# A change to a kernel

A Trainium2 kernel in Tile for eight cores. Each change is traced through the code before it is run; then its result is given, and at the end why.

## The inputs

From the reference program:

~~~python
D_MODEL = 2048
BATCH = 1
SEQ = 512
DEPTH = 2
CHUNK = 64
N_MEM = 256
N_A_LAYERS = DEPTH // 2
N_B_LAYERS = DEPTH - N_A_LAYERS
D_RNN = 3 * D_MODEL // 4
RNN_BLOCK = 128
N_RNN_BLOCKS = D_RNN // RNN_BLOCK
CONV_WIDTH = 4
LRU_C = 8.0
SB_HEAD_DIM = 128
D_SB = 3 * D_MODEL // 4
N_SB_HEADS = D_SB // SB_HEAD_DIM
N_MEM_HEADS = 4
MEM_HEAD_DIM = 128
D_MEM = N_MEM_HEADS * MEM_HEAD_DIM
D_MIX = D_RNN + D_MEM
Q_BLOCK = 128
EPS = 1e-6
kernel_name = "yoco_rglru_stickbreaking_memory_trunk"
_drawn_inputs = setup_float32
def setup_float32(seed: int = 0) -> dict:
    key = jax.random.key(0)
    ks = jax.random.split(key, 24)
    f32 = jnp.float32
    def normal(k, shape, scale):
        return jax.random.normal(k, shape, f32) * scale
    def gain(k, shape):
        return 1.0 + 0.02 * jax.random.normal(k, shape, f32)
    a_pow = jax.random.uniform(ks[13], (N_A_LAYERS, D_RNN), f32, 0.9, 0.999)
    s = a_pow ** (1.0 / LRU_C)
    lru_lambda = jnp.log(s) - jnp.log1p(-s)
    return {
        "x": normal(ks[0], (BATCH, SEQ, D_MODEL), 1.0),
        "mem": normal(ks[1], (BATCH, N_MEM, D_MODEL), 1.0),
        "mem_norm": gain(ks[2], (D_MODEL,)),
        "w_mem_kv": normal(ks[3], (DEPTH, D_MODEL, 2 * D_MEM), D_MODEL ** -0.5),
        "norm_a": gain(ks[4], (N_A_LAYERS, D_MODEL)),
        "w_in_a": normal(ks[5], (N_A_LAYERS, D_MODEL, 2 * D_RNN + 2 * D_MEM), D_MODEL ** -0.5),
        "conv_w": normal(ks[6], (N_A_LAYERS, CONV_WIDTH, D_RNN), CONV_WIDTH ** -0.5),
        "conv_b": normal(ks[7], (N_A_LAYERS, D_RNN), 0.01),
        "w_rec_gate": normal(ks[8], (N_A_LAYERS, N_RNN_BLOCKS, RNN_BLOCK, RNN_BLOCK), RNN_BLOCK ** -0.5),
        "b_rec_gate": normal(ks[9], (N_A_LAYERS, D_RNN), 0.01),
        "w_in_gate": normal(ks[10], (N_A_LAYERS, N_RNN_BLOCKS, RNN_BLOCK, RNN_BLOCK), RNN_BLOCK ** -0.5),
        "b_in_gate": normal(ks[11], (N_A_LAYERS, D_RNN), 0.01),
        "lru_lambda": lru_lambda,
        "w_out_a": normal(ks[12], (N_A_LAYERS, D_MIX, D_MODEL), D_MIX ** -0.5),
        "kv_norm": gain(ks[14], (D_MODEL,)),
        "w_kv": normal(ks[15], (D_MODEL, 2 * D_SB), D_MODEL ** -0.5),
        "norm_b": gain(ks[16], (N_B_LAYERS, D_MODEL)),
        "w_in_b": normal(ks[17], (N_B_LAYERS, D_MODEL, 2 * D_SB + 2 * D_MEM), D_MODEL ** -0.5),
        "w_out_b": normal(ks[18], (N_B_LAYERS, D_SB + D_MEM, D_MODEL), (D_SB + D_MEM) ** -0.5),
        "final_norm": gain(ks[19], (D_MODEL,)),
    }
def setup_float32(seed=0):
    import zlib
    import numpy as np
    out = dict(_drawn_inputs(seed))
    spreads = {}
    factors = {'mem_norm': 8.0,
     'norm_a': 6.601,
     'b_rec_gate': 8.0,
     'b_in_gate': 8.0,
     'kv_norm': 8.0,
     'norm_b': 8.0,
     'final_norm': 2.916}
    for name, (base, spread) in spreads.items():
        noise = np.random.default_rng([zlib.crc32(name.encode()), seed]).standard_normal(out[name].shape)
        drawn = base * np.exp(spread * noise) if base else spread * noise
        out[name] = __import__('jax').numpy.asarray(drawn.astype(out[name].dtype))
    for name, factor in factors.items():
        out[name] = (out[name] * factor).astype(out[name].dtype)
    return out
def setup_inputs():
    return {k: jnp.asarray(v).astype(jnp.bfloat16) for k, v in setup_float32(0).items()}
~~~

## The kernel

This version passes the check below.

~~~python
import ml_dtypes
import numpy as np
import concourse.bass as bass
import concourse.tile as tile
from concourse import mybir
BF = mybir.dt.bfloat16
F32 = mybir.dt.float32
H = mybir.dt.float16
ALU = mybir.AluOpType
AF = mybir.ActivationFunctionType
AX = mybir.AxisListType
D = 2048
EPS = 1e-6
SCALE = 128 ** -0.5
ALL8 = ("core_a", "core_b", "hbm")
CH = [(0, 256), (256, 256)]
GRP = [[0, 1], [2], [3]]
def input_shard_spec():
    return {
        "w_mem_kv": ("core_a", None, ("core_b", "hbm")),
        "w_out_a": (None, None, ALL8),
        "w_out_b": (None, None, ALL8),
        "final_norm": (ALL8,),
    }
def kernel(tc, ins, outs):
    nc = tc.nc
    with (
        tc.sbuf_pool(name="per", bufs=1) as per,
        tc.sbuf_pool(name="wk", bufs=2) as wk,
        tc.psum_pool(name="ps", bufs=2) as ps,
    ):
        E = mybir.EngineType
        with tc.manual_schedule(engines={E.PE, E.Activation, E.DVE, E.Pool, E.SP}):
            body(tc, nc, ins, outs[0], per, wk, ps)
def run(g):
    for _ in g:
        pass
class Weaver:
    def __init__(self):
        self.bgs = []
    def spawn(self, g):
        self.bgs.append([g, 0])
    def step(self, b):
        if callable(b[1]):
            assert b[1]()
            b[1] = 0
        n = next(b[0], None)
        if n is None:
            self.bgs.remove(b)
            return False
        b[1] = n if callable(n) else b[1] + n
        return True
    def tick(self, w):
        for b in list(self.bgs):
            if callable(b[1]):
                if not b[1]():
                    continue
                b[1] = 0
            b[1] -= w
            while not callable(b[1]) and b[1] <= 0 and self.step(b):
                pass
    def join(self, g):
        for b in list(self.bgs):
            if b[0] is g:
                while self.step(b):
                    pass
    def main(self, g):
        for w in g:
            self.tick(w)
def hook(g, n, fn):
    for i, w in enumerate(g):
        yield w
        if i + 1 == n:
            fn()
def body(tc, nc, ins, out, per, wk, ps):
    V, S, G, PE = nc.vector, nc.scalar, nc.gpsimd, nc.tensor
    def P(shape, dt, name):
        return per.tile(shape, dt, name=name)
    def acc(name):
        return ps.tile([128, 2, 256], F32, name=name, tag="acc", bufs=2)
    def misc(shape, dt, name):
        return ps.tile(shape, dt, name=name, tag="misc", bufs=2)
    def obank(name):
        return ps.tile([128, 2, 128], F32, name=name, tag="oo", bufs=2)
    def tp(shape, name, dt=H):
        return ps.tile(shape, dt, name=name, tag="tp", bufs=2)
    pid = nc.sync.partition_id()
    hi = pid // 6
    off_x = nc.sync.snap(pid * 256 + hi * 1536)
    off_g = nc.sync.snap(pid * 256 + hi * 512 + 1536)
    off_k = nc.sync.snap(pid % 6 * 256)
    off_v = nc.sync.snap(off_k + 1536)
    off_b = nc.sync.snap(pid % 6 * 2)
    off_d = nc.sync.snap(pid * 256)
    off_s = nc.sync.snap(pid * 128)
    par = PE.snap(PE.partition_id() % 2)
    eye = np.eye(128, dtype=np.float32)
    later = np.where(np.arange(128)[None, :] >= np.arange(128)[:, None], -1e20, 0.0)
    cbt = nc.inline_tensor(np.concatenate([eye, later], axis=1).astype(ml_dtypes.bfloat16), "cbt")
    sel = np.zeros((8, 128, 4), np.float32)
    for r in range(8):
        rec = 1.0 if r < 6 else 0.0
        sel[r, :, 0] = -rec / 16.0
        sel[r, :, 1] = (1.0 - rec) * 0.5
        sel[r, :, 2] = rec * -0.5
    selt = nc.inline_tensor(sel.reshape(1024, 4), "selt")
    consts = P([128, 256], BF, "consts")
    zeros = P([128, 256], BF, "zeros")
    V.memset(zeros[:], 0.0)
    warmed = []
    def warm(n):
        warmed.append(n)
        w = misc([128, 256], F32, f"warm{len(warmed)}")
        for _ in range(n):
            PE.matmul(w[:], lhsT=zeros[:, 0:128], rhs=zeros[:], start=True, stop=True)
    S.dma_start(out=consts[:], in_=cbt[:, :])
    ident, nmask = consts[:, 0:128], consts[:, 128:256]
    selc = P([128, 4], F32, "selc")
    def nat(name):
        return wk.tile([128, D], BF, name=name, tag="nat", bufs=4)
    def W(name):
        return P([128, 16, 256], BF, name)
    def kview(ap):
        return ap.rearrange("(k p) n -> p k n", p=128)
    last = []
    def load(dst, src):
        i = nc.sync.dma_start(out=dst, in_=src)
        if len(last) >= 4:
            tc.add_manual_dep(i.ins, last[-4].ins.name,
                              mybir.DependencyInfo(mybir.DependencyClass.Sync, mybir.DependencyReason.DATA),
                              reason="keep the DMA queues short")
        last.append(i)
    def load_w(w, view, step=4):
        for k in range(0, 16, step):
            load(w[:, k:k + step, :], view[:, k:k + step, :])
    def load_t(t, view):
        for j in range(2):
            load(t[:, 1024 * j:1024 * j + 1024], view[:, 1024 * j:1024 * j + 1024])
    xf, mf = ins["x"][0], ins["mem"][0]
    wmk = wk.tile([128, 16, 256], BF, name="wmk", tag="wmk", bufs=1)
    wax, wag, woa = W("wax"), W("wag"), W("woa")
    raw = {n: W(n) for n in ("wkk", "wkv", "wbq", "wbg")}
    wkk, wkv, wbq, wbg = (raw[n][:].bitcast(H) for n in ("wkk", "wkv", "wbq", "wbg"))
    xo = P([128, 4, 256], BF, "xo")
    wri = P([128, 2, 2, 128], BF, "wri")
    fg = P([128, 256], BF, "fg")
    pt = P([32, 128], BF, "pt")
    ptb = P([48, 128], BF, "ptb")
    own = wk.tile([128, D], BF, name="own", tag="tr")
    ssq = P([128, 2], F32, "ssq")
    dmp = wk.tile([128, D], BF, name="dmp", tag="tr")
    def gain_rows(dst, n):
        v = ins[n][0] if len(ins[n].shape) == 2 else ins[n][:]
        S.dma_start(out=dst, in_=v.rearrange("(k p) -> k p", p=128))
    gain_rows(pt[16:32, :], "mem_norm")
    gain_rows(pt[0:16, :], "norm_a")
    mt = [nat(f"mt{i}") for i in range(2)]
    xt = [nat(f"xt{i}") for i in range(2)]
    wmv = kview(ins["w_mem_kv"][0])
    wia = kview(ins["w_in_a"][0])
    load(mt[0][:, 0:1024], mf[0:128, 0:1024])
    load(mt[1][:, 0:1024], mf[128:256, 0:1024])
    load(own[0:64, :], xf[bass.ds(nc.sync.snap(pid * 64), 64), :])
    load(own[64:96, :], mf[bass.ds(nc.sync.snap(pid * 32), 32), :])
    load(mt[0][:, 1024:2048], mf[0:128, 1024:2048])
    load(mt[1][:, 1024:2048], mf[128:256, 1024:2048])
    S.activation(dmp[0:96, 0:1024], own[0:96, 0:1024], AF.Square, accum_out=ssq[0:96, 0:1])
    off_ks = S.snap(S.partition_id() % 6 * 256)
    for u in range(2):
        S.dma_start(out=ptb[32 + 4 * u:36 + 4 * u, :], in_=ins["conv_w"][0, :, bass.ds(off_ks + 128 * u, 128)])
    row = 40
    for n in ["conv_b", "b_rec_gate", "b_in_gate", "lru_lambda"]:
        S.dma_start(out=ptb[row:row + 2, :],
                    in_=ins[n][0, bass.ds(off_ks, 256)].rearrange("(u p) -> u p", u=2))
        row += 2
    gain_rows(ptb[0:16, :], "kv_norm")
    gain_rows(ptb[16:32, :], "norm_b")
    load_w(wmk, wmv)
    for i in range(2):
        load_t(xt[i], xf[128 * i:128 * i + 128, :])
    load_w(wax, wia[:, :, bass.ds(off_x, 256)])
    nc.sync.dma_start(out=selc[:], in_=selt[bass.ds(off_s, 128), :])
    nc.sync.dma_start(out=wri[:, 0], in_=ins["w_rec_gate"][0, bass.ds(off_b, 2)].rearrange("u p n -> p u n"))
    nc.sync.dma_start(out=wri[:, 1], in_=ins["w_in_gate"][0, bass.ds(off_b, 2)].rearrange("u p n -> p u n"))
    for i in range(2, 4):
        xt.append(nat(f"xt{i}"))
        load_t(xt[i], xf[128 * i:128 * i + 128, :])
    load_w(wag, wia[:, :, bass.ds(off_g, 256)])
    kvv = kview(ins["w_kv"][:, :])
    wib = kview(ins["w_in_b"][0])
    load_w(raw["wkk"], kvv[:, :, bass.ds(off_k, 256)])
    load_w(woa, kview(ins["w_out_a"][0]))
    load(xo[:], xf[:, bass.ds(off_d, 256)].rearrange("(a p) n -> p a n", p=128))
    load_w(raw["wbq"], wib[:, :, bass.ds(off_x, 256)])
    load_w(raw["wkv"], kvv[:, :, bass.ds(off_v, 256)])
    load_w(raw["wbg"], wib[:, :, bass.ds(off_g, 256)])
    load(fg[:], ins["final_norm"][:].partition_broadcast(128))
    identh = P([128, 128], H, "identh")
    ident32 = P([128, 128], F32, "ident32")
    ones32 = P([128, 128], F32, "ones32")
    ones1 = P([128, 1], BF, "ones1")
    mhalf = P([128, 2], F32, "mhalf")
    V.memset(ones32[:], 1.0)
    V.memset(ones1[:], 1.0)
    V.memset(mhalf[:], -0.5)
    V.tensor_copy(out=ident32[:], in_=ident)
    V.tensor_copy(out=identh[:], in_=ident)
    GA, GM, GK, GB, CW, CB, BR, LAM = 0, 16, 32, 48, 64, 72, 74, 78
    prm = P([128, 128], F32, "prm")
    def gains():
        t = tp([128, 32], "prm_ps", BF)
        PE.transpose(t[:], pt[:], ident[0:32, 0:32])
        V.tensor_copy(out=prm[:, 0:32], in_=t[:])
    hb = P([128, 4], F32, "hb")
    lam = prm[:, LAM:LAM + 2]
    la1, la2, sp = P([128, 2], F32, "la1"), P([128, 2], F32, "la2"), P([128, 2], F32, "sp")
    c1, c2 = P([128, 2], F32, "c1"), P([128, 2], F32, "c2")
    cdg = P([128, 8, 128], BF, "cdg")
    def lru_params():
        t = tp([128, 48], "prm_ps2", BF)
        PE.transpose(t[:], ptb[:], ident[0:48, 0:48])
        V.tensor_copy(out=prm[:, 32:80], in_=t[:])
        S.activation(la1[:], lam, AF.Abs)
        S.activation(la2[:], la1[:], AF.Exp, scale=-1.0)
        S.activation(la1[:], la2[:], AF.Ln, bias=1.0)
        S.activation(la2[:], la2[:], AF.Tanh)
        V.tensor_scalar(hb[:], prm[:, BR:BR + 4], 0.5, None, op0=ALU.mult)
        V.tensor_scalar(sp[:], lam, -1.0, 0.0, op0=ALU.mult, op1=ALU.max)
        for i in range(8):
            V.tensor_scalar(cdg[:, i, :], ident, prm[:, CW + i:CW + i + 1], None, op0=ALU.mult)
        V.tensor_add(sp[:], sp[:], la1[:])
        V.tensor_scalar(c1[:], sp[:], -8.0, None, op0=ALU.mult)
        V.tensor_scalar(c2[:], sp[:], -4.0, None, op0=ALU.mult)
    kvall = P([128, 8, 512], H, "kvall")
    yall = [P([128, 8, 2 * n], H, f"yall{c}") for c, (_, n) in enumerate(CH)]
    hall = [P([128, 8, 2 * n + 2 * (n // 128)], H, f"hall{c}") for c, (_, n) in enumerate(CH)]
    rall = P([128, 8, 96], F32, "rall")
    shared = [rall, kvall] + yall + hall
    def half(t, g):
        f = t[:].rearrange("p r n -> p (r n)")
        w = t.shape[1] * t.shape[2] // 2
        return f[:, w * g:w * g + w].rearrange("p (r n) -> p r n", r=8)
    ydst = [yall[0][:], half(yall[1], 0), half(yall[1], 1)]
    fdst = [hall[0][:], half(hall[1], 0), half(hall[1], 1)]
    def split(dst, src):
        d = dst.rearrange("p (t s) -> p t s", s=2)
        V.tensor_scalar(d[:, :, 0], src, 1.0 / D, None, op0=ALU.mult)
        V.scalar_tensor_tensor(d[:, :, 1], src, 1.0 / D, d[:, :, 0], op0=ALU.mult, op1=ALU.subtract)
    def rstd_of(ssq, n, name, scale=1.0):
        ms = wk.tile([128, 2], F32, name=f"ms_{name}", tag="ms")
        rs = P([128, 2], F32, f"rs_{name}")
        V.tensor_scalar(ms[:, 0:n], ssq, scale, EPS, op0=ALU.mult, op1=ALU.add)
        G.tensor_tensor(rs[:, 0:n], ms[:, 0:n], mhalf[:, 0:n], op=ALU.pow)
        return rs
    def rows(rs, nt, name):
        dg = wk.tile([128, 2, 128], F32, name=f"dg{name}", tag="sq")
        rp = misc([128, 256], F32, f"rp{name}")
        for t in range(nt):
            V.tensor_scalar(dg[:, t, :], ident32[:], rs[:, t:t + 1], None, op0=ALU.mult)
            PE.matmul(rp[:, 128 * t:128 * t + 128], lhsT=ones32[:], rhs=dg[:, t, :], start=True, stop=True)
        R = wk.tile([128, 256], F32, name=f"R{name}", tag="R")
        S.activation(R[:, 0:128 * nt], rp[:, 0:128 * nt], AF.Copy)
        return R
    def transposes(tiles, gain, dst, name):
        for k0 in range(0, 16, 4):
            t = ps.tile([128, 4, 256], BF, name=f"tp_{name}{k0}", tag="oo" if k0 % 8 and name != "x1" else "tp", bufs=2)
            for k in range(4):
                for i in range(2):
                    PE.transpose(t[:, k, 128 * i:128 * i + 128],
                                 tiles[i][:, 128 * (k0 + k):128 * (k0 + k) + 128], ident)
                yield 1
            for k in range(4):
                gcol = prm[:, gain + k0 + k:gain + k0 + k + 1]
                if k0 % 8:
                    S.activation(dst[:, k0 + k, :], t[:, k, :], AF.Copy, scale=gcol)
                else:
                    V.tensor_scalar(dst[:, k0 + k, :], t[:, k, :], gcol, None, op0=ALU.mult)
    def proj(a, w, src, n):
        for u in range(2):
            for k in range(16):
                PE.matmul(a[:, u, 0:n], lhsT=w[:, k, 128 * u:128 * u + 128], rhs=src(k),
                          start=(k == 0), stop=(k == 15))
                yield 1
    def mem_scores(qs, layer, name, tag):
        sc = []
        for u in range(2):
            s = ps.tile([128, 2, 256], F32, name=f"ms_{name}{u}", tag=tag, bufs=2)
            for t in range(2):
                PE.matmul(s[:, t, :], lhsT=qs[u][:, 128 * t:128 * t + 128],
                          rhs=kvall[:, bass.ds(par + 4 * layer, 1), 256 * u:256 * u + 256].rearrange("p a n -> p (a n)"),
                          start=True, stop=True)
            mx = wk.tile([128, 2], F32, name=f"mx_{name}{u}", tag="mx")
            V.tensor_reduce(mx[:], s[:], axis=AX.X, op=ALU.max)
            V.tensor_scalar(mx[:], mx[:], -SCALE, None, op0=ALU.mult)
            sc.append((s, mx))
        return sc
    def mem_exp(smx, name):
        s, mx = smx
        p = wk.tile([128, 2, 256], H, name=f"p_{name}", tag="p")
        l = wk.tile([128, 2], F32, name=f"l_{name}", tag="l")
        for t in range(2):
            S.activation(p[:, t, :], s[:, t, :], AF.Exp, bias=mx[:, t:t + 1], scale=SCALE, accum_out=l[:, t:t + 1])
        return p, l
    def mem_norm(p, l):
        V.reciprocal(l[:], l[:])
        for t in range(2):
            V.tensor_scalar(p[:, t, :], p[:, t, :], l[:, t:t + 1], None, op0=ALU.mult)
    def mem_flip(p, name):
        pT = tp([128, 2, 256], f"pT_{name}")
        for t in range(2):
            for m in range(2):
                PE.transpose(pT[:, m, 128 * t:128 * t + 128], p[:, t, 128 * m:128 * m + 128], identh)
        pTs = wk.tile([128, 2, 256], H, name=f"pTs_{name}", tag="pTs")
        V.tensor_copy(out=pTs[:], in_=pT[:])
        return pTs
    with tc.collective(
        replica_groups=[list(range(8))], shared_outs=[t[:] for t in shared], sems=6 + 2 * len(GRP)
    ) as cc:
        free = list(cc.sems)
        def gather(dst, src):
            s = free.pop(0)
            inc = cc.remote_dma_broadcast_einops(dst, src, remote_sem=s, repeat="R p f -> S p R f")
            return lambda: cc.wait_inc(s, inc, acquire=[dst])
        mT = wk.tile([128, 16, 256], H, name="mT", tag="uT")
        V.scalar_tensor_tensor(dmp[0:96, 1024:D], own[0:96, 1024:D], 1.0, own[0:96, 1024:D],
                               op0=ALU.mult, op1=ALU.mult, accum_out=ssq[0:96, 1:2])
        ms0, rs0 = P([128, 1], F32, "ms0"), P([128, 1], F32, "rs0")
        V.tensor_add(ms0[0:96, :], ssq[0:96, 0:1], ssq[0:96, 1:2])
        V.tensor_scalar(ms0[0:96, :], ms0[0:96, :], 1.0 / D, EPS, op0=ALU.mult, op1=ALU.add)
        G.tensor_tensor(rs0[0:96, :], ms0[0:96, :], mhalf[0:96, 0:1], op=ALU.pow)
        dg0 = P([128, 96], F32, "dg0")
        rp0 = misc([128, 96], F32, "rp0")
        rown = P([128, 96], F32, "rown")
        uTs = [None, None]
        W_ = Weaver()
        def x_in(c):
            uTs[c] = wk.tile([128, 16, 256], H, name=f"uT{c}", tag="uT")
            yield from transposes(xt[2 * c:2 * c + 2], GA, uTs[c], f"x{c}")
        warm(30)
        trm = transposes(mt, GM, mT, "m")
        for _ in range(4):
            next(trm)
        gains()
        for _ in range(4):
            next(trm)
        V.tensor_scalar(dg0[0:96, :], ident32[0:96, 0:96], rs0[0:96, :], None, op0=ALU.mult)
        PE.matmul(rp0[:], lhsT=ones32[0:96, :], rhs=dg0[0:96, :], start=True, stop=True)
        V.tensor_copy(out=rown[:], in_=rp0[:])
        got_r = gather(rall[:], rown[:])
        run(trm)
        lru_params()
        am = acc("am")
        W_.spawn(x_in0 := x_in(0))
        W_.main(proj(am, wmk, lambda k: mT[:, k, :], 256))
        W_.join(x_in0)
        got_r()
        def rx(c):
            return rall[:, 4 * c:4 * c + 4, 0:64]
        def byrow(t):
            return t.rearrange("p (a b) -> p a b", b=64)
        kvo = P([128, 512], H, "kvo")
        for u in range(2):
            V.tensor_mul(kvo[:, 256 * u:256 * u + 256].rearrange("p (a b) -> p a b", b=32),
                         am[:, u, :].rearrange("p (a b) -> p a b", b=32), rall[:, :, 64:96])
        wob = wk.tile([128, 16, 256], BF, name="wob", tag="wmk", bufs=1)
        load_w(wob, kview(ins["w_out_b"][0]))
        got_kv = gather(kvall[:], kvo[:])
        vms = P([128, 2, 2, 2, 128], H, "vms")
        def mem_values(layer):
            t = tp([128, 2, 2, 128], f"vt{layer}")
            for u in range(2):
                for m in range(2):
                    PE.transpose(t[:, u, m, :],
                                 kvall[:, bass.ds(par + 4 * layer + 2, 1), 256 * u + 128 * m:256 * u + 128 * m + 128]
                                 .rearrange("p a n -> p (a n)"), identh)
            V.tensor_scalar(vms[:, layer], t[:], selc[:, 1:2], None, op0=ALU.mult)
        xh = P([128, 2, 3 + 512], H, "xh")
        V.memset(xh[:, :, 0:3], 0.0)
        hprev = [None, None]
        ctx = [dict() for _ in CH]
        def a_x(c):
            t0, n = CH[c]
            ax = acc(f"ax{c}")
            yield from proj(ax, wax, lambda k: uTs[c][:, k, :], n)
            for u in range(2):
                V.tensor_mul(byrow(xh[:, u, 3 + t0:3 + t0 + n]), byrow(ax[:, u, :]), rx(c))
        def a_g(c):
            t0, n = CH[c]
            d = ctx[c]
            ag = acc(f"ag{c}")
            yield from proj(ag, wag, lambda k: uTs[c][:, k, :], n)
            gr = wk.tile([128, 2, 256], F32, name=f"gra{c}", tag="gr")
            for u in range(2):
                V.tensor_mul(byrow(gr[:, u, :]), byrow(ag[:, u, :]), rx(c))
            d["gr"] = d["gra"] = gr
        def a_chain(c):
            t0, n = CH[c]
            d = ctx[c]
            if c == 0:
                got_kv()
            yield 5
            xc = wk.tile([128, 2, 256], H, name=f"xc{c}", tag="xc")
            for u in range(2):
                cv = misc([128, 256], F32, f"cv{c}{u}")
                for w in range(4):
                    PE.matmul(cv[:], lhsT=cdg[:, 4 * u + w, :], rhs=xh[:, u, t0 + w:t0 + w + n],
                              start=(w == 0), stop=(w == 3))
                V.tensor_scalar(xc[:, u, :], cv[:], prm[:, CB + u:CB + u + 1], None, op0=ALU.add)
            yield 5
            tr = wk.tile([128, 2, 2, 256], F32, name=f"tr{c}", tag="tr")
            for u in range(2):
                gt = misc([128, 2, 256], F32, f"gt{c}{u}")
                for q in range(2):
                    PE.matmul(gt[:, q, :], lhsT=wri[:, q, u, :], rhs=xc[:, u, :], start=True, stop=True)
                for q in range(2):
                    S.activation(tr[:, q, u, :], gt[:, q, :], AF.Tanh, bias=hb[:, 2 * q + u:2 * q + u + 1], scale=0.5)
            if c == 0:
                mem_values(0)
            qs = [xh[:, u, 3 + t0:3 + t0 + n] for u in range(2)]
            sc = mem_scores(qs, 0, f"a{c}", "oo")
            aa = wk.tile([128, 2, 256], F32, name=f"aa{c}", tag="aa")
            a2 = wk.tile([128, 2, 256], F32, name=f"a2{c}", tag="a2")
            th = wk.tile([128, 2, 256], F32, name=f"th{c}", tag="th")
            for u in range(2):
                S.activation(aa[:, u, :], tr[:, 0, u, :], AF.Exp, bias=c2[:, u:u + 1], scale=c2[:, u:u + 1])
                S.activation(th[:, u, :], tr[:, 0, u, :], AF.Tanh, bias=c2[:, u:u + 1], scale=c2[:, u:u + 1])
            ix = tr[:, 1]
            V.scalar_tensor_tensor(ix, tr[:, 1], 1.0, xc[:], op0=ALU.add, op1=ALU.mult)
            pl = [mem_exp(sc[u], f"a{c}{u}") for u in range(2)]
            yield 16
            V.tensor_mul(a2[:], aa[:], aa[:])
            V.scalar_tensor_tensor(a2[:], a2[:], 1.0, th[:], op0=ALU.add, op1=ALU.mult)
            for u in range(2):
                mem_norm(*pl[u])
            yield 16
            pT = [mem_flip(pl[u][0], f"a{c}{u}") for u in range(2)]
            if c == 1:
                yield lambda: "got_h" in ctx[0]
            yield lambda: d.get("gr") is not None
            gr = d["gr"]
            tg = wk.tile([128, 2, 256], F32, name=f"tg{c}", tag="tg")
            S.activation(tg[:], gr[:], AF.Tanh, scale=0.5)
            S.activation(a2[:], a2[:], AF.Sqrt, scale=selc[:, 0:1])
            V.scalar_tensor_tensor(tg[:], tg[:], 1.0, gr[:], op0=ALU.add, op1=ALU.mult)
            yield 4
            V.tensor_mul(ix, ix, a2[:])
            om = misc([128, 2, 256], F32, f"om{c}")
            for u in range(2):
                for m in range(2):
                    PE.matmul(om[:, u, :], lhsT=vms[:, 0, u, m, :], rhs=pT[u][:, m, :], start=(m == 0), stop=(m == 1))
            hh = ix
            for u in range(2):
                init = 0.0 if c == 0 else hprev[u]
                V.tensor_tensor_scan(hh[:, u, :], aa[:, u, :], tr[:, 1, u, :], init, op0=ALU.mult, op1=ALU.add)
                hprev[u] = hh[:, u, n - 1:n]
            yy = wk.tile([128, 2, 256], H, name=f"yy{c}", tag="yy")
            V.tensor_add(th[:], om[:], hh[:])
            V.tensor_mul(yy[:], th[:], tg[:])
            d["got_y"] = gather(yall[c][:], yy[:].rearrange("p u n -> p (u n)"))
        hms = []
        def out_a(c):
            t0, n = CH[c]
            nt = n // 128
            ah = acc(f"ah{c}")
            for j in range(2):
                for t in range(nt):
                    PE.matmul(ah[:, j, 128 * t:128 * t + 128], lhsT=xo[:, t0 // 128 + t, 128 * j:128 * j + 128],
                              rhs=ident, start=(t == 0), stop=False)
                for k in range(16):
                    r, u = k // 2, k % 2
                    PE.matmul(ah[:, j, :], lhsT=woa[:, k, 128 * j:128 * j + 128],
                              rhs=yall[c][:, r, n * u:n * u + n], start=False, stop=(k == 15))
                    yield 1
            hm = P([128, 2 * n + 2 * nt], H, f"hm{c}")
            sq = wk.tile([128, 2, 256], BF, name=f"sq{c}", tag="sq")
            S.activation(sq[:], ah[:], AF.Square)
            V.tensor_copy(out=hm[:, 0:2 * n], in_=ah[:].rearrange("p u n -> p (u n)"))
            pss = misc([128, 2], F32, f"pss{c}")
            for t in range(nt):
                for j in range(2):
                    PE.matmul(pss[:, t:t + 1], lhsT=sq[:, j, 128 * t:128 * t + 128], rhs=ones1[:],
                              start=(j == 0), stop=(j == 1))
            split(hm[:, 2 * n:], pss[:, 0:nt])
            ctx[c]["got_h"] = gather(hall[c][:], hm[:])
            hms.append(hm)
        kT = P([128, 2, 512], H, "kT")
        vv = [P([128, 256], H, f"vv{j}") for j in range(4)]
        def fold(n, w, col, eng, ks=range(16)):
            for k in ks:
                eng.tensor_scalar(w[:, k, :], raw[n][:, k, :], prm[:, col + k:col + k + 1], None, op0=ALU.mult)
        def hk(c):
            n = CH[c][1]
            return lambda k: hall[c][:, k // 2, n * (k % 2):n * (k % 2) + n]
        def b_rows(c):
            n = CH[c][1]
            d = ctx[c]
            ss = wk.tile([128, 2], F32, name=f"ss{c}", tag="ss")
            V.tensor_reduce(ss[:], hall[c][:, :, 2 * n:].rearrange("p r (t s) -> p t r s", s=2), axis=AX.XY, op=ALU.add)
            rs = rstd_of(ss[:], 2, f"b{c}")
            d["R"] = rows(rs, 2, f"b{c}")
            vsc = wk.tile([128, 2], F32, name=f"vsc{c}", tag="vsc")
            V.tensor_scalar(vsc[:], rs[:], selc[:, 2:3], None, op0=ALU.mult)
            d["vsc"] = vsc
        def b_k(c):
            t0, n = CH[c]
            d = ctx[c]
            ak = acc(f"ak{c}")
            yield from hook(proj(ak, wkk, hk(c), n), 20, lambda: b_rows(c))
            for u in range(2):
                V.tensor_mul(kT[:, u, t0:t0 + n], ak[:, u, :], d["R"][:])
        def b_q(c):
            t0, n = CH[c]
            d = ctx[c]
            qT = d["qT"] = wk.tile([128, 2, 256], H, name=f"qT{c}", tag="qT")
            aq = acc(f"aq{c}")
            yield from proj(aq, wbq, hk(c), n)
            for u in range(2):
                V.tensor_mul(qT[:, u, :], aq[:, u, :], d["R"][:])
        def b_v(c):
            t0, n = CH[c]
            d = ctx[c]
            for t in range(n // 128):
                av = acc(f"av{c}{t}")
                for k in range(16):
                    PE.matmul(av[:, 0, :], lhsT=hk(c)(k)[:, 128 * t:128 * t + 128], rhs=wkv[:, k, :],
                              start=(k == 0), stop=(k == 15))
                    yield 1
                S.activation(vv[t0 // 128 + t][:], av[:, 0, :], AF.Copy, scale=d["vsc"][:, t:t + 1])
            d["v"] = True
        def b_g(c):
            t0, n = CH[c]
            d = ctx[c]
            ag = acc(f"bg{c}")
            yield from proj(ag, wbg, hk(c), n)
            gr = wk.tile([128, 2, 256], F32, name=f"gr{c}", tag="gr")
            for u in range(2):
                V.tensor_mul(gr[:, u, :], ag[:, u, :], d["R"][:])
            tg = wk.tile([128, 2, 256], F32, name=f"tgb{c}", tag="tg")
            S.activation(tg[:], gr[:], AF.Tanh, scale=0.5)
            V.scalar_tensor_tensor(gr[:], tg[:], 1.0, gr[:], op0=ALU.add, op1=ALU.mult)
            d["gr"] = gr
        def stick_z(c, t, u):
            d = ctx[c]
            i = CH[c][0] // 128 + t
            nk = 128 * (i + 1)
            z = misc([128, 512], F32, f"z{c}{u}{t}")
            PE.matmul(z[:, 0:nk], lhsT=d["qT"][:, u, 128 * t:128 * t + 128], rhs=kT[:, u, 0:nk], start=True, stop=False)
            PE.matmul(z[:, nk - 128:nk], lhsT=ident, rhs=nmask, start=False, stop=True)
            kp = wk.tile([128, 512], F32, name=f"kp{c}{u}{t}", tag="a2")
            S.activation(kp[:, 0:nk], z[:, 0:nk], AF.Sigmoid, scale=-SCALE)
            return kp
        def stick_w(c, t, u, kp):
            i = CH[c][0] // 128 + t
            nk = 128 * (i + 1)
            sc = wk.tile([128, 513], F32, name=f"sc{c}{u}{t}", tag="th")
            V.memset(sc[:, nk:nk + 1], 1.0)
            V.tensor_tensor_scan(sc[:, nk - 1::-1], kp[:, nk - 1::-1], kp[:, nk - 1::-1], 1.0,
                                 op0=ALU.mult, op1=ALU.min)
            wq = wk.tile([128, 512], H, name=f"wq{c}{u}{t}", tag="sq")
            V.scalar_tensor_tensor(wq[:, 0:nk], kp[:, 0:nk], 1.0, sc[:, 1:nk + 1], op0=ALU.subtract, op1=ALU.mult)
            return wq
        def stick_t(c, t, u, wq):
            i = CH[c][0] // 128 + t
            wt = tp([128, 4, 128], f"wt{c}{u}{t}")
            for j in range(i + 1):
                PE.transpose(wt[:, j, :], wq[:, 128 * j:128 * j + 128], identh)
            ws = wk.tile([128, 4, 128], H, name=f"ws{c}{u}{t}", tag="xc")
            S.activation(ws[:, 0:i + 1, :], wt[:, 0:i + 1, :], AF.Copy)
            return ws
        def stick_pv(c, t, u, ws, pTs):
            d = ctx[c]
            i = CH[c][0] // 128 + t
            if u == 0:
                d[f"oo{t}"] = obank(f"oo{c}{t}")
            oo = d[f"oo{t}"]
            for m in range(2):
                PE.matmul(oo[:, u, :], lhsT=vms[:, 1, u, m, :], rhs=pTs[u][:, m, 128 * t:128 * t + 128],
                          start=(m == 0), stop=False)
            for j in range(i + 1):
                PE.matmul(oo[:, u, :], lhsT=vv[j][:, 128 * u:128 * u + 128], rhs=ws[:, j, :],
                          start=False, stop=(j == i))
        sent = []
        def send_y(c, t, yy, off, last_t):
            d = ctx[c]
            if c == 1:
                yy, off = wk.tile([128, 2, 128], H, name=f"yb{t + 2}", tag="yyt"), 0
            V.tensor_mul(yy[:, :, off:off + 128], d[f"oo{t}"][:], d["gr"][:, :, 128 * t:128 * t + 128])
            if last_t:
                g = len(sent)
                sent.append(gather(ydst[g], yy[:].rearrange("p u n -> p (u n)")))
        def b_chain(c, wait_v):
            d = ctx[c]
            items = [(t, u) for t in range(2) for u in range(2)]
            yield 6
            sc = mem_scores([d["qT"][:, u, :] for u in range(2)], 1, f"b{c}", "misc")
            pl = [mem_exp(sc[u], f"b{c}{u}") for u in range(2)]
            yield 14
            for u in range(2):
                mem_norm(*pl[u])
            yield 4
            pTs = [mem_flip(pl[u][0], f"b{c}{u}") for u in range(2)]
            yield 2
            kp = {0: stick_z(c, *items[0])}
            yield 4
            yy = wk.tile([128, 2, 256], H, name="yb0", tag="yy") if c == 0 else None
            for i, (t, u) in enumerate(items):
                if i + 1 < 4:
                    kp[i + 1] = stick_z(c, *items[i + 1])
                wq = stick_w(c, t, u, kp[i])
                yield 8 + 2 * c
                if i == 3:
                    yield lambda: d["gr"] is not d["gra"]
                    send_y(c, 0, yy, 0, c == 1)
                ws = stick_t(c, t, u, wq)
                yield 4
                if i == 0:
                    yield lambda: "v" in d
                stick_pv(c, t, u, ws, pTs)
            send_y(c, 1, yy, 128, True)
        def out_b(g):
            sent[g]()
            ts = GRP[g]
            nt = len(ts)
            n = 128 * nt
            src = ydst[g]
            fm = P([128, 258 * nt], H, f"fm{g}")
            sf = wk.tile([128, 2], F32, name=f"sfl{g}", tag="l")
            for a, t in enumerate(ts):
                c = t // 2
                off = 128 * (t % 2)
                ab = acc(f"ab{t}")
                for j in range(2):
                    PE.matmul(ab[:, 0, 128 * j:128 * j + 128], lhsT=hms[c][:, 256 * j + off:256 * j + off + 128],
                              rhs=ident, start=(j == 0), stop=False)
                for k in range(16):
                    r, u = k // 2, k % 2
                    PE.matmul(ab[:, 0, :], lhsT=src[:, r, n * u + 128 * a:n * u + 128 * a + 128], rhs=wob[:, k, :],
                              start=False, stop=(k == 15))
                    yield 1
                sq = wk.tile([128, 256], BF, name=f"sqf{g}{t}", tag="sqf")
                S.activation(sq[:], ab[:, 0, :], AF.Square, accum_out=sf[:, a:a + 1])
                V.tensor_mul(fm[:, 256 * a:256 * a + 256], ab[:, 0, :], fg[:])
            split(fm[:, 256 * nt:], sf[:, 0:nt])
            ctx[0][f"got_f{g}"] = gather(fdst[g], fm[:])
        def final(g):
            ctx[0][f"got_f{g}"]()
            ts = GRP[g]
            nt = len(ts)
            hc = fdst[g]
            ss = wk.tile([128, 2], F32, name=f"sf{g}", tag="ss")
            V.tensor_reduce(ss[:, 0:nt], hc[:, :, 256 * nt:].rearrange("p r (t s) -> p t r s", s=2), axis=AX.XY, op=ALU.add)
            rs = rstd_of(ss[:, 0:nt], nt, f"f{g}")
            for a, t in enumerate(ts):
                ot = wk.tile([128, 8, 256], BF, name=f"ot{t}", tag="nat", bufs=4)
                for e in range(2):
                    o, i = ot[:, 4 * e:4 * e + 4, :], hc[:, 4 * e:4 * e + 4, 256 * a:256 * a + 256]
                    if e:
                        S.activation(o, i, AF.Copy, scale=rs[:, a:a + 1])
                    else:
                        V.tensor_scalar(o, i, rs[:, a:a + 1], None, op0=ALU.mult)
                    nc.sync.dma_start(out=out[0, 128 * t:128 * t + 128, 1024 * e:1024 * e + 1024],
                                      in_=o.rearrange("p r n -> p (r n)"))
        def do(fn):
            fn()
            yield 0
        def folding(n, w, col, step=1, act=0):
            for k in range(16):
                if k < act:
                    S.activation(w[:, k, :], raw[n][:, k, :], AF.Copy, scale=prm[:, col + k:col + k + 1])
                else:
                    fold(n, w, col, V, [k])
                yield step
        W_.spawn(x_in1 := x_in(1))
        W_.main(a_x(0))
        W_.join(x_in1)
        A0, A1 = a_chain(0), a_chain(1)
        W_.spawn(A0)
        W_.main(a_g(0))
        W_.main(a_x(1))
        W_.spawn(A1)
        fK = folding("wkk", wkk, GK, 2, 8)
        W_.spawn(fK)
        W_.main(a_g(1))
        W_.join(A0)
        ctx[0]["got_y"]()
        W_.main(out_a(0))
        W_.join(A1)
        W_.join(fK)
        mem_values(1)
        fQ = folding("wbq", wbq, GB, 0, 8)
        run(fQ)
        ctx[0]["got_h"]()
        W_.main(b_k(0))
        W_.main(b_q(0))
        B0, B1 = b_chain(0, None), b_chain(1, None)
        W_.spawn(B0)
        ctx[1]["got_y"]()
        fV = folding("wkv", wkv, GK, 2, 8)
        W_.spawn(fV)
        W_.main(out_a(1))
        W_.join(fV)
        fG = folding("wbg", wbg, GB, 2, 8)
        W_.spawn(fG)
        W_.main(b_v(0))
        W_.join(fG)
        W_.main(b_g(0))
        ctx[1]["got_h"]()
        W_.main(b_k(1))
        W_.main(b_q(1))
        W_.join(B0)
        W_.spawn(B1)
        W_.main(b_v(1))
        W_.main(out_b(0))
        W_.main(b_g(1))
        W_.join(B1)
        final(0)
        for g in range(1, 3):
            run(out_b(g))
        for g in range(1, 3):
            final(g)
~~~

## The check

Each version is built for the chip and then run in the instruction-level simulator with its race detector on. The run must end, and the outputs must be finite and agree with the reference within bounds. A version can fail by a data race, a semaphore race, a deadlock, NaN or inf, wrong values, a read of memory that it has not written, or a refusal by the build. The simulator fills memory that was never written with NaN and refuses most reads of bytes that still belong to an earlier tile. Tile gives a tile its slot at its first write; tiles of one tag take their slots in the order in which the code first writes them, while other ready work may be reordered; a deadlock over slots is found when the kernel is built.

## Change 1, to the kernel above

~~~diff
--- before.py
+++ after.py
@@ -145,47 +145,43 @@
     wri = P([128, 2, 2, 128], BF, "wri")
     fg = P([128, 256], BF, "fg")
     pt = P([32, 128], BF, "pt")
-    ptb = P([48, 128], BF, "ptb")
+    ptb = P([32, 128], BF, "ptb")
+    ptc = P([16, 128], BF, "ptc")
     own = wk.tile([128, D], BF, name="own", tag="tr")
     ssq = P([128, 2], F32, "ssq")
     dmp = wk.tile([128, D], BF, name="dmp", tag="tr")
     def gain_rows(dst, n):
         v = ins[n][0] if len(ins[n].shape) == 2 else ins[n][:]
         S.dma_start(out=dst, in_=v.rearrange("(k p) -> k p", p=128))
+    gain_rows(pt[0:16, :], "norm_a")
     gain_rows(pt[16:32, :], "mem_norm")
-    gain_rows(pt[0:16, :], "norm_a")
     mt = [nat(f"mt{i}") for i in range(2)]
-    xt = [nat(f"xt{i}") for i in range(2)]
     wmv = kview(ins["w_mem_kv"][0])
     wia = kview(ins["w_in_a"][0])
-    load(mt[0][:, 0:1024], mf[0:128, 0:1024])
-    load(mt[1][:, 0:1024], mf[128:256, 0:1024])
-    load(own[0:64, :], xf[bass.ds(nc.sync.snap(pid * 64), 64), :])
-    load(own[64:96, :], mf[bass.ds(nc.sync.snap(pid * 32), 32), :])
-    load(mt[0][:, 1024:2048], mf[0:128, 1024:2048])
-    load(mt[1][:, 1024:2048], mf[128:256, 1024:2048])
-    S.activation(dmp[0:96, 0:1024], own[0:96, 0:1024], AF.Square, accum_out=ssq[0:96, 0:1])
-    off_ks = S.snap(S.partition_id() % 6 * 256)
+    off_r = nc.sync.snap(pid * 32)
+    for c in range(2):
+        load(own[32 * c:32 * c + 32, :], xf[bass.ds(off_r + 256 * c, 32), :])
+    load(own[64:96, :], mf[bass.ds(off_r, 32), :])
+    for j in range(2):
+        for i in range(2):
+            load(mt[i][:, 1024 * j:1024 * j + 1024], mf[128 * i:128 * i + 128, 1024 * j:1024 * j + 1024])
+    off_ks = G.snap(G.partition_id() % 6 * 256)
     for u in range(2):
-        S.dma_start(out=ptb[32 + 4 * u:36 + 4 * u, :], in_=ins["conv_w"][0, :, bass.ds(off_ks + 128 * u, 128)])
-    row = 40
+        G.dma_start(out=ptc[4 * u:4 * u + 4, :], in_=ins["conv_w"][0, :, bass.ds(off_ks + 128 * u, 128)])
+    row = 8
     for n in ["conv_b", "b_rec_gate", "b_in_gate", "lru_lambda"]:
-        S.dma_start(out=ptb[row:row + 2, :],
+        G.dma_start(out=ptc[row:row + 2, :],
                     in_=ins[n][0, bass.ds(off_ks, 256)].rearrange("(u p) -> u p", u=2))
         row += 2
-    gain_rows(ptb[0:16, :], "kv_norm")
-    gain_rows(ptb[16:32, :], "norm_b")
+    S.activation(dmp[0:96, 0:1024], own[0:96, 0:1024], AF.Square, accum_out=ssq[0:96, 0:1])
     load_w(wmk, wmv)
-    for i in range(2):
-        load_t(xt[i], xf[128 * i:128 * i + 128, :])
     load_w(wax, wia[:, :, bass.ds(off_x, 256)])
     nc.sync.dma_start(out=selc[:], in_=selt[bass.ds(off_s, 128), :])
     nc.sync.dma_start(out=wri[:, 0], in_=ins["w_rec_gate"][0, bass.ds(off_b, 2)].rearrange("u p n -> p u n"))
     nc.sync.dma_start(out=wri[:, 1], in_=ins["w_in_gate"][0, bass.ds(off_b, 2)].rearrange("u p n -> p u n"))
-    for i in range(2, 4):
-        xt.append(nat(f"xt{i}"))
-        load_t(xt[i], xf[128 * i:128 * i + 128, :])
     load_w(wag, wia[:, :, bass.ds(off_g, 256)])
+    load(ptb[0:16, :], ins["kv_norm"][:].rearrange("(k p) -> k p", p=128))
+    load(ptb[16:32, :], ins["norm_b"][0].rearrange("(k p) -> k p", p=128))
     kvv = kview(ins["w_kv"][:, :])
     wib = kview(ins["w_in_b"][0])
     load_w(raw["wkk"], kvv[:, :, bass.ds(off_k, 256)])
@@ -216,10 +212,14 @@
     la1, la2, sp = P([128, 2], F32, "la1"), P([128, 2], F32, "la2"), P([128, 2], F32, "sp")
     c1, c2 = P([128, 2], F32, "c1"), P([128, 2], F32, "c2")
     cdg = P([128, 8, 128], BF, "cdg")
+    def b_gains():
+        t = tp([128, 32], "prm_ps3", BF)
+        PE.transpose(t[:], ptb[:], ident[0:32, 0:32])
+        V.tensor_copy(out=prm[:, 32:64], in_=t[:])
     def lru_params():
-        t = tp([128, 48], "prm_ps2", BF)
-        PE.transpose(t[:], ptb[:], ident[0:48, 0:48])
-        V.tensor_copy(out=prm[:, 32:80], in_=t[:])
+        t = tp([128, 16], "prm_ps2", BF)
+        PE.transpose(t[:], ptc[:], ident[0:16, 0:16])
+        V.tensor_copy(out=prm[:, 64:80], in_=t[:])
         S.activation(la1[:], lam, AF.Abs)
         S.activation(la2[:], la1[:], AF.Exp, scale=-1.0)
         S.activation(la1[:], la2[:], AF.Ln, bias=1.0)
@@ -314,14 +314,14 @@
         V.tensor_copy(out=pTs[:], in_=pT[:])
         return pTs
     with tc.collective(
-        replica_groups=[list(range(8))], shared_outs=[t[:] for t in shared], sems=6 + 2 * len(GRP)
+        replica_groups=[list(range(8))], shared_outs=[t[:] for t in shared], sems=8 + 2 * len(GRP)
     ) as cc:
         free = list(cc.sems)
         def gather(dst, src):
             s = free.pop(0)
             inc = cc.remote_dma_broadcast_einops(dst, src, remote_sem=s, repeat="R p f -> S p R f")
             return lambda: cc.wait_inc(s, inc, acquire=[dst])
-        mT = wk.tile([128, 16, 256], H, name="mT", tag="uT")
+        mT = wk.tile([128, 16, 256], H, name="mT", tag="uT", bufs=1)
         V.scalar_tensor_tensor(dmp[0:96, 1024:D], own[0:96, 1024:D], 1.0, own[0:96, 1024:D],
                                op0=ALU.mult, op1=ALU.mult, accum_out=ssq[0:96, 1:2])
         ms0, rs0 = P([128, 1], F32, "ms0"), P([128, 1], F32, "rs0")
@@ -331,16 +331,24 @@
         dg0 = P([128, 96], F32, "dg0")
         rp0 = misc([128, 96], F32, "rp0")
         rown = P([128, 96], F32, "rown")
-        uTs = [None, None]
         W_ = Weaver()
-        def x_in(c):
-            uTs[c] = wk.tile([128, 16, 256], H, name=f"uT{c}", tag="uT")
-            yield from transposes(xt[2 * c:2 * c + 2], GA, uTs[c], f"x{c}")
-        warm(30)
+        xs = P([128, 2, 16, 32], H, "xs")
+        warm(22)
+        gains()
+        xtp = ps.tile([128, 16, 64], BF, name="xtp", tag="oo", bufs=2)
+        for k in range(16):
+            PE.transpose(xtp[:, k, :], own[0:64, 128 * k:128 * k + 128], ident[0:64, 0:64])
+        def xall(c):
+            return hall[c][:].rearrange("p r n -> p (r n)")[:, 0:4096].rearrange("p (r n) -> p r n", r=8)
+        for c in range(2):
+            V.tensor_tensor(xs[:, c], xtp[:, :, 32 * c:32 * c + 32],
+                            prm[:, GA:GA + 16].unsqueeze(2).to_broadcast([128, 16, 32]), op=ALU.mult)
+        got_x = [gather(xall(c), xs[:, c].rearrange("p k n -> p (k n)")) for c in range(2)]
+        def uT(c):
+            return lambda k: xall(c).rearrange("p r (k n) -> p r k n", k=16)[:, :, k, :]
         trm = transposes(mt, GM, mT, "m")
         for _ in range(4):
             next(trm)
-        gains()
         for _ in range(4):
             next(trm)
         V.tensor_scalar(dg0[0:96, :], ident32[0:96, 0:96], rs0[0:96, :], None, op0=ALU.mult)
@@ -348,22 +356,26 @@
         V.tensor_copy(out=rown[:], in_=rp0[:])
         got_r = gather(rall[:], rown[:])
         run(trm)
+        am = acc("am")
+        run(proj(am, wmk, lambda k: mT[:, k, :], 256))
         lru_params()
-        am = acc("am")
-        W_.spawn(x_in0 := x_in(0))
-        W_.main(proj(am, wmk, lambda k: mT[:, k, :], 256))
-        W_.join(x_in0)
+        got_x[0]()
         got_r()
         def rx(c):
-            return rall[:, 4 * c:4 * c + 4, 0:64]
+            return rall[:, :, 32 * c:32 * c + 32]
         def byrow(t):
-            return t.rearrange("p (a b) -> p a b", b=64)
+            return t.rearrange("p (a b) -> p a b", b=32)
         kvo = P([128, 512], H, "kvo")
         for u in range(2):
             V.tensor_mul(kvo[:, 256 * u:256 * u + 256].rearrange("p (a b) -> p a b", b=32),
                          am[:, u, :].rearrange("p (a b) -> p a b", b=32), rall[:, :, 64:96])
         wob = wk.tile([128, 16, 256], BF, name="wob", tag="wmk", bufs=1)
-        load_w(wob, kview(ins["w_out_b"][0]))
+        def load_wob(after):
+            first = len(last)
+            load_w(wob, kview(ins["w_out_b"][0]))
+            tc.add_manual_dep(last[first].ins, after.ins.name,
+                              mybir.DependencyInfo(mybir.DependencyClass.Sync, mybir.DependencyReason.DATA),
+                              reason="after the exchange of h")
         got_kv = gather(kvall[:], kvo[:])
         vms = P([128, 2, 2, 2, 128], H, "vms")
         def mem_values(layer):
@@ -381,14 +393,14 @@
         def a_x(c):
             t0, n = CH[c]
             ax = acc(f"ax{c}")
-            yield from proj(ax, wax, lambda k: uTs[c][:, k, :], n)
+            yield from proj(ax, wax, uT(c), n)
             for u in range(2):
                 V.tensor_mul(byrow(xh[:, u, 3 + t0:3 + t0 + n]), byrow(ax[:, u, :]), rx(c))
         def a_g(c):
             t0, n = CH[c]
             d = ctx[c]
             ag = acc(f"ag{c}")
-            yield from proj(ag, wag, lambda k: uTs[c][:, k, :], n)
+            yield from proj(ag, wag, uT(c), n)
             gr = wk.tile([128, 2, 256], F32, name=f"gra{c}", tag="gr")
             for u in range(2):
                 V.tensor_mul(byrow(gr[:, u, :]), byrow(ag[:, u, :]), rx(c))
@@ -434,8 +446,6 @@
                 mem_norm(*pl[u])
             yield 16
             pT = [mem_flip(pl[u][0], f"a{c}{u}") for u in range(2)]
-            if c == 1:
-                yield lambda: "got_h" in ctx[0]
             yield lambda: d.get("gr") is not None
             gr = d["gr"]
             tg = wk.tile([128, 2, 256], F32, name=f"tg{c}", tag="tg")
@@ -456,6 +466,8 @@
             yy = wk.tile([128, 2, 256], H, name=f"yy{c}", tag="yy")
             V.tensor_add(th[:], om[:], hh[:])
             V.tensor_mul(yy[:], th[:], tg[:])
+            if c == 1:
+                yield lambda: "got_h" in ctx[0]
             d["got_y"] = gather(yall[c][:], yy[:].rearrange("p u n -> p (u n)"))
         hms = []
         def out_a(c):
@@ -507,7 +519,9 @@
             ak = acc(f"ak{c}")
             yield from hook(proj(ak, wkk, hk(c), n), 20, lambda: b_rows(c))
             for u in range(2):
-                V.tensor_mul(kT[:, u, t0:t0 + n], ak[:, u, :], d["R"][:])
+                i = V.tensor_mul(kT[:, u, t0:t0 + n], ak[:, u, :], d["R"][:])
+            if c == 0:
+                load_wob(i)
         def b_q(c):
             t0, n = CH[c]
             d = ctx[c]
@@ -670,12 +684,12 @@
                 else:
                     fold(n, w, col, V, [k])
                 yield step
-        W_.spawn(x_in1 := x_in(1))
         W_.main(a_x(0))
-        W_.join(x_in1)
         A0, A1 = a_chain(0), a_chain(1)
         W_.spawn(A0)
         W_.main(a_g(0))
+        b_gains()
+        got_x[1]()
         W_.main(a_x(1))
         W_.spawn(A1)
         fK = folding("wkk", wkk, GK, 2, 8)
~~~

### Trace

1. Hunks in order.
- Parameters: `ptb` shrinks to 32 rows; new `ptc` has 16.
- Loads: `xt` tiles and their loads go; `own` holds 32 x rows of each chunk plus 32 mem rows; conv and LRU parameters move to the Pool queue, `ptb` to SP.
- `b_gains` is new (tag `tp`); `lru_params` writes `prm[:, 64:80]`.
- `sems` goes from 12 to 14; `mT` gets `bufs=1`.
- Each core transposes its own 64 x rows into `xtp` (tag `oo`), scales into `xs`, and gathers into `hall[0]` and `hall[1]`; `uT(c)` is a view of them.
- `rx`/`byrow` go from 64 to 32; the `wob` load moves to `b_k(0)`; the `got_h` yield in `a_chain(1)` moves to just before its gather.

2. Parameter rows. `conv_w` fills `ptc` rows 0–7. `row = 8` then gives conv_b 8–9, b_rec_gate 10–11, b_in_gate 12–13 and lru_lambda 14–15. Transposed into `prm[:, 64:80]` these are columns 64–71, 72, 74, 76 and 78, matching CW=64, CB=72, BR=74, LAM=78. `ptb` gives kv_norm at 32–47 and norm_b at 48–63, matching GK and GB. All 16 and all 32 rows are written before the transposes, and `ident[0:16, 0:16]` and `ident[0:32, 0:32]` fit their inputs.

3. Is `prm[:, 32:64]` written before its first read? Its readers are the folds, the earliest being `fK`, spawned after `b_gains()`. `prm[:, 0:32]` is read by the `xs` multiply and by `transposes`; `gains()` now stands ahead of both. `lru_params()` precedes the spawn of A0, the first reader of `cdg`, `hb` and `c2`. Closed.

4. Token order. Core r loads x rows 32r..32r+31 into `own[0:32]` and 256+32r.. into `own[32:64]`; for r=7, c=1 the last row is 256+224+31=511. `xtp[:, k, 32c:32c+32]` therefore holds features 128k.. for those tokens. Slot r of `xall(c)` holds 16×32 values, and `[:, :, k, :]` gives [128, 8, 32], with token 32r+n in natural order. `rown` column j belongs to `own` row j, so `rall[:, :, 32*c:32*c+32]` is the statistic of the same tokens. Mem columns stay 64:96. Values agree, since the old path also applied the gain first and the row scale after the projection.

5. Extents and operands. `hall[c]` is 8×(512+4)=4128 columns; the view takes 4096. `xs[:, c]` flattens to 512 per rank, matching. `xtp` is 16×64×2 = 2048 bytes, exactly one bank, like other `oo` tiles. Each transpose writes 64 bf16, an even run starting on a 4-byte boundary, so no half-word is lost, per the Trainium skill's PSUM page. The `xs` multiply has one PSUM input and one SBUF input, within that page's limit of one. The matmul moving operand becomes a three-dimensional [128, 8, 32] against a 256-column output: 256 elements on each side, 32-element contiguous runs. Whether the builder compares shapes or only counts is not in the printed lines; the pattern itself is an ordinary access pattern with partitions in dim 0.

6. Semaphores. Gathers: x twice, r, kv, y twice, h twice, three from `send_y`, three from `out_b`: 14. `sems=8 + 2 * len(GRP)` with three groups is 14. Each `pop(0)` gives a fresh one, so no wait can be met by another gather's increment.

7. Can a remote h write land in `hall[0]` while this core still reads x there? A peer sends h(0) after `ctx[0]["got_y"]()`, which needs y(0) from every core. This core's y(0) is `yy`, from `th` and `tg`; `tg` needs `gr`, the output of `a_g(0)`, and `th` comes through the scan from `xh`, the output of `a_x(0)`. Both projections' reads of `uT(0)` finish first. For `hall[1]`, h(1) follows `ctx[1]["got_y"]()`, and y(1) depends on `a_x(1)` and `a_g(1)` likewise. That dependency chain closes the race. On the reading side `got_x[0]()` precedes `a_x(0)`, and `got_x[1]()` precedes `a_x(1)`.

8. The moved yield. A1 may now run its middle during `out_a(0)`. Could it use `hprev` before A0 sets it? A1 stops at `d.get("gr")`; `gr` for chunk 1 is set at the end of `a_g(1)`, after its last tick, and `W_.join(A0)` comes next. So the scan follows A0's. At `W_.join(A1)`, `out_a(0)` has already set `got_h`, so `assert b[1]()` holds. The y(1) gather still follows the h(0) gather in the code. `om1` and `pss0` share `misc`, each read promptly by V work that needs nothing later.

9. `load_wob`. `i` is the second `kT` multiply; the first of four SP loads waits for it. The SP queue behind it carries only the rest of `wob` and the final output DMAs. That multiply needs h(0), which needs y(0) from every core and no `wob`. The `wmk` slot is free after the `am` projection. `out_b` reads `wob` later. No cycle.

10. Slots. `uT` holds only `mT`, so one buffer suffices; that frees 8192 bytes against 2048 for `xs` and 256 for `ptc`. `nat` holds two `mt`, later four `ot`. `own` keeps its `tr` slot until the PE transposes finish; `tr0` comes much later. In `oo`, `xtp` is first written before the mem tiles and released by the two `xs` multiplies, which need only `own` and `gains()`. In `tp`, `prm_ps3` waits for the `ptb` loads on SP, which depend on earlier loads alone.

11. Nothing found fails. The riskiest new access is the reuse of `hall` for x and then h, closed by `V.tensor_mul(yy[:], th[:], tg[:])` standing ahead of the y gather. The remaining doubt is the builder's acceptance of the three-dimensional moving operand. The forecast is that the version passes.

Verdict before the run: it passes the check (chance of passing: 82 in 100).

### Result

The version passed the check.

## Why change 1 passed

A near version failed with a data race:

~~~text
concourse.bass_interp.WorkerRaceCondition: Worker process crashed during simulation: 1 (exit code 1), 2 (exit code 1), 3 (exit code 1), 4 (exit code 1), 5 (exit code 1), 6 (exit code 1), 7 (exit code 1), 8 (exit code 1)
Worker 1 raised bass_rust.RaceCondition: Multi-core race on yall0_209: prior op issued by core 0, current op issued by core 2 (detected on core 0)
WRITE(yall0_209) without proper synchronization with prior op READ(yall0_209) which is core 0 PE instruction #347, but this WRITE is only synchronized with core 0 PE instructions through #209.
[cut]
~~~

From that version to this one:

~~~diff
--- before.py
+++ after.py
@@ -339,10 +339,12 @@
         for k in range(16):
             PE.transpose(xtp[:, k, :], own[0:64, 128 * k:128 * k + 128], ident[0:64, 0:64])
+        def xall(c):
+            return hall[c][:].rearrange("p r n -> p (r n)")[:, 0:4096].rearrange("p (r n) -> p r n", r=8)
         for c in range(2):
             V.tensor_tensor(xs[:, c], xtp[:, :, 32 * c:32 * c + 32],
                             prm[:, GA:GA + 16].unsqueeze(2).to_broadcast([128, 16, 32]), op=ALU.mult)
-        got_x = [gather(yall[c][:], xs[:, c].rearrange("p k n -> p (k n)")) for c in range(2)]
+        got_x = [gather(xall(c), xs[:, c].rearrange("p k n -> p (k n)")) for c in range(2)]
         def uT(c):
-            return lambda k: yall[c][:].rearrange("p r (k n) -> p r k n", k=16)[:, :, k, :]
+            return lambda k: xall(c).rearrange("p r (k n) -> p r k n", k=16)[:, :, k, :]
         trm = transposes(mt, GM, mT, "m")
         for _ in range(4):
~~~

The easiest place to break is the landing buffer. A peer pushes into it, and no wait on the receiving core by itself holds a peer's later push back; `cc.wait_inc` orders this core's later accesses to the acquired buffer. The rule, from the message: a remote write must be ordered after the earlier reads of those bytes on the receiving core.

In the near version x landed in `yall[c]`. Core 2's y(0) needs core 0's x, row statistics and memory K/V shares, whose gathers the code all places before core 0's `a_x(0)`. Nothing in it needs core 0's `a_x(0)` or `a_g(0)`. So core 2 could write `yall0` while core 0's PE still read x there: READ #347, ordered only through #209. The message does not name #347, but the PE's other reads of `yall[0]`, in `out_a(0)` and `out_b(0)`, are the same in the version that passed, so it belongs to one of those two projections. Likely #209 belongs to the work behind the K/V share.

With `xall(c)` x lands in `hall[c]`, whose next writer is h. A peer's h(0) reads its `yall[0]` after `ctx[0]["got_y"]()`, so it needs y(0) from every core. Core 0's y(0) comes from `V.tensor_mul(yy[:], th[:], tg[:])`: `tg` descends from `a_g(0)`, and `th`, through the scan, from `a_x(0)`. Both projections have finished reading x. The same chain through y(1) covers `hall[1]`.

On a chip. No chip run of this version is shown, and a pass in the simulator leaves that open.

The trace in hindsight. Step 7 decided it: it asked whether a peer's h could land on x still being read, and closed it through `ctx[0]["got_y"]()` and y(0)'s descent from both projections. The recounts hold: 14 gathers against `8 + 2 * 3` semaphores, 8 × 516 = 4128 columns against 4096 used, last x row 511, `xtp` 2048 bytes, `uT` freeing 8192 against 2048 and 256. Step 5 left the builder's acceptance of the [128, 8, 32] moving operand open, on lines not printed; the pass settles it. Step 9's "carries only" also assumes the gathers' sends are not issued on SP, which the printed lines do not show.

To carry over. When a gather is made to land in a buffer that a later gather also fills, check that the later push of every peer is ordered after this core's last read of the first contents, as here by something the peer has received that is computed from that read.
